# A change to a kernel

A Trainium2 kernel in raw Bass. Each change is traced through the code before it is run; then its result is given, and at the end why.

## The inputs

From the reference program:

~~~python
D_MODEL = 1024
BATCH = 1
SEQ = 256
DEPTH = 1
N_MEM = 256
EPS = 1e-6
FOX_HEADS = 8
FOX_HEAD_DIM = 64
FOX_WIDTH = FOX_HEADS * FOX_HEAD_DIM
Q_BLOCK = 128
GDN_HEADS = 4
GDN_HEAD_DIM = 128
GDN_WIDTH = GDN_HEADS * GDN_HEAD_DIM
CONV_WIDTH = 4
CHUNK = 64
MIX_WIDTH = FOX_WIDTH + GDN_WIDTH
IN_PROJ_SIZES = (FOX_WIDTH, FOX_WIDTH, FOX_WIDTH, FOX_HEADS,
                 GDN_WIDTH, GDN_WIDTH, GDN_WIDTH, GDN_WIDTH, GDN_HEADS, GDN_HEADS)
IN_PROJ_WIDTH = sum(IN_PROJ_SIZES)
SPLIT_POINTS = tuple(np.cumsum(IN_PROJ_SIZES)[:-1].tolist())
MEM_HEADS = 4
MEM_HEAD_DIM = D_MODEL // MEM_HEADS
D_FF = 2816
FFN_RESIDUAL_WEIGHT = 0.5
CONV_WIDTH_2 = D_MODEL
CONV_TAPS = 31
DIFF_HEADS = 8
DIFF_HEAD_DIM = 64
DIFF_V_DIM = 2 * DIFF_HEAD_DIM
QK_WIDTH = DIFF_HEADS * 2 * DIFF_HEAD_DIM
ATTN_WIDTH = DIFF_HEADS * DIFF_V_DIM
ROPE_THETA = 500000.0
ROPE_DIM = DIFF_HEAD_DIM // 4
IN_SIZES = (CONV_WIDTH_2, CONV_WIDTH_2, QK_WIDTH, QK_WIDTH, ATTN_WIDTH, D_MODEL, D_MODEL)
def setup_inputs(seed=0):
    out = dict(first_inputs(seed))
    for name, value in second_inputs(seed + 1).items():
        if name != "x":
            out[name + "_2"] = value
    return out
def setup_inputs(seed=0):
    import zlib
    import numpy as np
    out = dict(_drawn_inputs(seed))
    spreads = {}
    factors = {'ffn1_post_norm': 3.338,
     'gdn_out_norm': 3.304,
     'mix_post_norm': 2.901,
     'mem_pre_norm': 3.858,
     'mem_kv_norm': 2.733,
     'mem_post_norm': 3.343,
     'ffn2_pre_norm': 4.346,
     'ffn2_post_norm': 6.842,
     'norm1_g_2': 6.874,
     'conv_dw_b_2': 64.0,
     'conv_ln_g_2': 43.695,
     'conv_ln_b_2': 64.0,
     'b_pw2_2': 64.0,
     'q_norm_g_2': 8.0,
     'k_norm_g_2': 8.0,
     'lambda_q1_2': 64.0,
     'lambda_k1_2': 64.0,
     'lambda_q2_2': 8.0,
     'lambda_k2_2': 8.0,
     'subln_g_2': 39.775,
     'norm2_g_2': 6.784,
     'router_bias_2': 8.0}
    for name, (base, spread) in spreads.items():
        noise = np.random.default_rng([zlib.crc32(name.encode()), seed]).standard_normal(out[name].shape)
        drawn = base * np.exp(spread * noise) if base else spread * noise
        out[name] = __import__('jax').numpy.asarray(drawn.astype(out[name].dtype))
    for name, factor in factors.items():
        out[name] = (out[name] * factor).astype(out[name].dtype)
    return out
~~~

## The kernel

This version passes the check below. Parts that the changes do not touch are left out, as marked.

~~~python
from contextlib import ExitStack
import math
import numpy as np
import concourse.bass as bass
from concourse import mybir
F32 = mybir.dt.float32
F32R = mybir.dt.float32r
I32 = mybir.dt.int32
ALU = mybir.AluOpType
ACT = mybir.ActivationFunctionType
AX = mybir.AxisListType
P = 128
D = 1024
DC = D // P
S = 256
T = S // P
# ... lines 17 to 20 left out
N_EXP = 64
NS = 4
SLOT = DC * 512 + 2 * D
# ... lines 24 to 29 left out
class Steps:
    def __init__(self, eng, own):
        self.eng, self.own, self.count = eng, own, {}
    def __call__(self, ins, sem=None):
        sem = self.own if sem is None else sem
        self.count[sem.name] = self.count.get(sem.name, 0) + 1
        ins.then_inc(sem, 1)
        self.eng.wait_ge(sem, self.count[sem.name])
class Queue:
    def __init__(self, eng, full, free):
        self.eng, self.full, self.free, self.n = eng, full, free, 0
    def fill(self):
        if self.n >= 8:
            self.eng.wait_ge(self.free, self.n - 7)
        self.n += 1
        return (self.n - 1) % 8
    def take(self):
        self.n += 1
        self.eng.wait_ge(self.full, self.n)
        return (self.n - 1) % 8
    def emptied(self):
        if self.n:
            self.eng.wait_ge(self.free, self.n)
class Banks:
    def __init__(self, eng, full, free, banks):
        self.eng, self.full, self.free, self.banks, self.n = eng, full, free, banks, 0
    def fill(self):
        if self.n >= len(self.banks):
            self.eng.wait_ge(self.free, self.n - len(self.banks) + 1)
        self.n += 1
        return self.banks[(self.n - 1) % len(self.banks)]
    def take(self):
        self.n += 1
        self.eng.wait_ge(self.full, self.n)
        return self.banks[(self.n - 1) % len(self.banks)]
    def emptied(self):
        self.eng.wait_ge(self.free, self.n)
# ... lines 67 to 79 left out
def program(nc, A, out, ctx):
    sems = {}
    def sem(name):
        if name not in sems:
            sems[name] = ctx.enter_context(nc.semaphore(name))
        return sems[name]
    def sb(name, shape, dt=F32):
        return ctx.enter_context(nc.sbuf_tensor(name, shape, dt))
    ring = [sb(f"ring{i}", [P, SLOT]) for i in range(NS)]
    wide = [r[:, 0:DC * 512].rearrange("p (c n) -> p c n", c=DC) for r in ring]
    down = [r[:, DC * 512:SLOT].rearrange("p (f n) -> p f n", f=2) for r in ring]
    h = sb("h", [P, T, D])
    xn = sb("xn", [P, T, D])
    xT = sb("xT", [P, DC, S])
    ident = sb("ident", [P, P])
    tri1 = sb("tri1", [P, 2 * P])
    tri, ones = tri1[:, 0:P], tri1[:, P:2 * P]
# ... lines 97 to 101 left out
    earlier = sb("earlier", [P, 8, 8])
    eps = sb("eps", [P, 1])
    eps4 = sb("eps4", [P, 1])
    stat = sb("stat", [P, 32])
    sm = sb("sm", [P, 528])
# ... lines 107 to 109 left out
    ps = [ctx.enter_context(nc.psum_tensor(f"bank{i}", [P, 512], F32)) for i in range(8)]
    hybrid_gates = nc.dram_tensor("hybrid_gates", [2, P, T, D], F32).ap()
    def view(t, start, shape):
        v = t[:, start:start + int(np.prod(shape))]
        names = "abcd"[:len(shape)]
        if len(shape) > 1:
            v = v.rearrange(f"p ({' '.join(names)}) -> p {' '.join(names)}",
                            **{k: s for k, s in zip(names, shape)})
        return v
# ... lines 119 to 122 left out
    def every(ap, *shape):
        for _ in shape:
            ap = ap.unsqueeze(1)
        return ap.to_broadcast([ap.shape[0], *shape, ap.shape[-1]])
    def along(ap, n):
        ap = ap.unsqueeze(len(ap.shape))
        return ap.to_broadcast([*ap.shape[:-1], n])
    psum_full, psum_free = sem("psum_full"), sem("psum_free")
# ... lines 131 to 144 left out
    class Pe:
# ... lines 146 to 155 left out
        def get(self):
            self.sets += 1
            self.eng.wait_ge(operands_set, self.sets)
        def leave_out(self, n):
            self.q.n += n
            self.eng.sem_inc(psum_full, n)
        def released(self):
            release.append((psum_full, self.q.n))
    class Vec:
# ... lines 165 to 170 left out
        def ask(self):
            self.eng.sem_inc(scalar_in, 1)
        def answer(self):
            self.outs += 1
            self.eng.wait_ge(scalar_out, self.outs)
        def hand(self):
            b = self.q.take()
            handed.append((b, self.q.n))
            return b
        def pass_on(self, n):
            for _ in range(n):
                self.q.n += 1
                passed.append(((self.q.n - 1) % 8, self.q.n))
            self.do.count[psum_free.name] = self.do.count.get(psum_free.name, 0) + n
        def taken_back(self):
            self.eng.wait_ge(psum_free, self.do.count[psum_free.name])
        def give_back(self, n):
            self.eng.sem_inc(psum_free, n)
            self.do.count[psum_free.name] = self.do.count.get(psum_free.name, 0) + n
# ... lines 190 to 197 left out
    class Act:
# ... lines 199 to 203 left out
        def get(self):
            self.ins += 1
            self.eng.wait_ge(scalar_in, self.ins)
        def put(self):
            self.eng.sem_inc(scalar_out, 1)
        def take(self):
            b, full = passed[self.own]
            self.own += 1
            self.eng.wait_ge(psum_full, full)
            return b
        def taken(self):
            self.eng.wait_ge(psum_free, passed[self.own - 1][1])
# ... lines 216 to 218 left out
        def hand(self):
            self.hands += 1
            return handed[self.hands - 1]
        def full(self, hand):
            self.eng.wait_ge(psum_full, hand[1])
            return ps[hand[0]]
# ... lines 225 to 287 left out
    def vec_to_features_shared(v, dst, chunks, gain=None, shift=None):
        for c in range(0, chunks, 2):
# ... lines 290 to 295 left out
            else:
                for k in range(2):
                    one = slice(c + k, c + k + 1)
                    more = (None, ALU.mult) if shift is None else \
# ... lines 300 to 302 left out
            ins.then_inc(psum_free, 1)
            v.do.count[psum_free.name] += 1
        v.taken_back()
    def act_to_features(a, dst, chunks, gain=None, shift=None):
        for c in range(2, chunks, 4):
            b = a.take()
            if gain is None:
                a.eng.activation(dst[:, c:c + 2, :], view(ps[b], 0, (2, S)), ACT.Copy)\
                 .then_inc(psum_free, 1)
            else:
                for k in range(2):
                    one = slice(c + k, c + k + 1)
                    how, more = (ACT.Copy, {}) if shift is None else \
# ... lines 316 to 318 left out
                ins.then_inc(psum_free, 1)
    def pe_tiles_to_features(pe, src, chunks):
        banks = [pe.q.fill() for _ in range(0, chunks, 2)]
        full = pe.q.n
        for t in range(T):
            pe.get()
            for c in range(chunks):
# ... lines 326 to 330 left out
                if t == T - 1 and c % 2:
                    ins.then_inc(psum_full, 1)
        pe.mods_before = None
    def pe_to_features(pe, src, chunks):
        for c in range(0, chunks, 2):
# ... lines 336 to 340 left out
            ins.then_inc(psum_full, 1)
# ... lines 342 to 344 left out
    def pe_tokens(pe, lhs, n=512, bias=None):
        w = wide[pe.slot()]
        for t in range(T):
# ... lines 348 to 353 left out
            ins.then_inc(psum_full, 1)
        pe.released()
    def pe_features(pe, rhs):
        w = wide[pe.slot()]
        for f in range(0, 4, 2):
# ... lines 359 to 364 left out
            ins.then_inc(psum_full, 1)
# ... lines 366 to 382 left out
    class Sp:
        def __init__(self, eng):
            self.eng, self.block = eng, 0
        def load(self, parts):
# ... lines 387 to 390 left out
            pairs = parts(b % NS)
# ... lines 392 to 430 left out
        for k, hand in enumerate(got):
# ... lines 432 to 449 left out
    def pe_ff(pe, tag, n):
# ... lines 451 to 468 left out
        for a, j in rounds(pe.eng, n, PEEL):
# ... lines 470 to 472 left out
            for f in range(2):
                pe.eng.wait_ge(low_set[f], b + 1)
                bank = ps[4 + 2 * (a % 2) + f]
                for k in range(2):
                    for c in range(DC):
                        if a == f == k == c % 2 == 0:
                            pe.get()
                        for i, (w, x) in enumerate(PAIRS):
                            ins = pe.eng.matmul(bank[:, k * S:(k + 1) * S],
# ... lines 482 to 484 left out
                                                skip_group_check=True)
# ... lines 486 to 498 left out
    def vec_cut_first(v, tag, base, p):
        high_set, low_set = ff_weight_sems(tag)
        v.eng.wait_ge(high_set[p], 1)
        v.eng.tensor_tensor(ff_w[p][1][:], raw_piece(base % NS, p), ff_w[p][0][:].bitcast(F32),
                            ALU.subtract).then_inc(low_set[p], 1)
    def act_ff(ac, tag, n, base):
        gu_full, silu_set, hidden_set, down_done = ff_sems(tag)
        high_set, _ = ff_weight_sems(tag)
        def cut(a, j, p):
            s = (base + a) % NS
            high = last_down[0] if p == 2 and a == n - 1 else ff_w[p][0]
            ac.eng.activation(high[:], raw_piece(s, p), ACT.Copy).then_inc(high_set[p], 1)
        def arrived(a, j):
            ac.eng.wait_ge(loaded[(base + a) % NS], 16 * LOADS * ((base + a) // NS + 1 + j))
        for a, j in rounds(ac.eng, n, PEEL):
            b = a + NS * j
            more = a + 1 < n
# ... lines 516 to 530 left out
    def vec_ff(v, tag, n, base):
# ... lines 532 to 534 left out
        def cut(a, j, p):
            v.eng.wait_ge(high_set[p], a + NS * j + 1)
            high, low = last_down if p == 2 and a == n - 1 else ff_w[p]
            v.eng.tensor_tensor(low[:], raw_piece((base + a) % NS, p),
                                high[:].bitcast(F32), ALU.subtract).then_inc(low_set[p], 1)
# ... lines 540 to 641 left out
    def pe_mod_parts(pe, full, fill):
        for n in range(2):
# ... lines 644 to 650 left out
            ins.then_inc(full, 1)
# ... lines 652 to 709 left out
    def mixer():
# ... lines 711 to 806 left out
        def pe_part(pe):
# ... lines 808 to 854 left out
            def scores(t):
# ... lines 856 to 1068 left out
            def product(half):
                for n in range(2):
                    for t in range(T):
                        for c in range(4 * half, 4 * half + 4):
                            ins = mm(ps[banks[2 * n + t]][:], xT[:, c, t * P:(t + 1) * P],
                                     w[n][:, c, :], start=c == 0, stop=c == DC - 1,
                                     skip_group_check=True)
                        if half:
                            ins.then_inc(psum_full, 1)
# ... lines 1078 to 1091 left out
        def vec_part(v):
            e, do, wait = v.eng, v.do, v.eng.wait_ge
            tt, ts, cp = e.tensor_tensor, e.tensor_scalar, e.tensor_copy
# ... lines 1095 to 1212 left out
            for t in range(T):
                kw = (t + 1) * P
                for heads in bank_heads(t, FH):
                    b = mine.take()
                    of = slice(heads[0], heads[-1] + 1, 2)
# ... lines 1218 to 1381 left out
    def memory():
# ... lines 1383 to 1393 left out
        def mem_rows():
            flat = ring[mem_block[0] % NS][:]
# ... lines 1396 to 1398 left out
        def pe_transposes(pe, to):
            left = list(range(0, DC, 2))
            def bank():
# ... lines 1402 to 1412 left out
                ins.then_inc(to.full, 1)
# ... lines 1414 to 1448 left out
        def pe_part(pe):
# ... lines 1450 to 1458 left out
            def last_values(t):
# ... lines 1460 to 1463 left out
                ins.then_inc(psum_full, 1)
# ... lines 1465 to 1473 left out
            for t in range(T):
                for hd in range(0, MH, 2):
# ... lines 1476 to 1481 left out
                    ins.then_inc(psum_full, 1)
# ... lines 1483 to 1487 left out
            for t in range(T):
                pe.get()
                for hd in range(0, MH, 2):
# ... lines 1491 to 1496 left out
                    ins.then_inc(psum_full, 1)
# ... lines 1498 to 1500 left out
            for c in range(0, DC, 2):
# ... lines 1502 to 1507 left out
                ins.then_inc(psum_full, 1)
# ... lines 1509 to 1514 left out
            def take(dst, n):
                for c in range(0, DC, 2):
                    b = v.q.take()
                    do(e.tensor_copy(dst[:, c:c + 2, :], view(ps[b], 0, (2, S))), psum_free)
# ... lines 1519 to 1603 left out
    def hybrid():
# ... lines 1605 to 1673 left out
        def pe_part(pe):
# ... lines 1675 to 1682 left out
            def features(to):
                w = wide[pe.slot()]
                for f in range(0, 4, 2):
# ... lines 1686 to 1691 left out
                    ins.then_inc(to.full, 1)
                release.append((to.full, to.n))
            def tokens(to, w, lhs, t, bias=None):
# ... lines 1695 to 1700 left out
                ins.then_inc(to.full, 1)
# ... lines 1702 to 1714 left out
            def to_features(to, src):
                for c in range(0, DC, 2):
# ... lines 1717 to 1721 left out
                    ins.then_inc(to.full, 1)
            def scores(t):
# ... lines 1724 to 1753 left out
            def y_features(t):
                wait(y_set, t + 1)
                src = y_attn[:, t].rearrange("p (q c) -> p c q", c=DC)
                for c0, to in ((0, to_vec), (4, to_act)):
# ... lines 1758 to 1760 left out
                    ins.then_inc(to.full, 1)
# ... lines 1762 to 1824 left out
        def vec_part(v):
            e, do = v.eng, v.do
            tt, ts, cp, stt = e.tensor_tensor, e.tensor_scalar, e.tensor_copy, \
# ... lines 1828 to 1842 left out
            left = 2 * math.pi
# ... lines 1844 to 1901 left out
            for i in range(2 * T):
# ... lines 1903 to 1911 left out
                do(tt(x1, x1, rot_b[:, i], ALU.subtract))
                do(tt(x2, x2, rot_a[:, i], ALU.add))
            e.sem_inc(qk_ready, 1)
            v.answer()
# ... lines 1916 to 1920 left out
            for c in range(0, HEADS, 2):
                b = mine.take()
                do(cp(qT[:, c:c + 2, :], view(ps[b], 0, (2, S))), vec_free)
            e.sem_inc(qT_set, 1)
            wait(gate_stored, 32)
            for t in range(T):
                for maps in bank_heads(t, MAPS):
# ... lines 1928 to 1930 left out
                    if t:
                        do(cp(dst[:, :, 0:P], got[:, :, 0:P]))
                    do(tt(dst[:, :, t * P:], got[:, :, t * P:], every(causal[:], len(maps)),
                          ALU.add), vec_free)
            for t in range(T):
                do(e.tensor_reduce(mx[:, t], tiles[t], AX.X, ALU.max))
                do(ts(mx[:, t], mx[:, t], -HD ** -0.5, None, ALU.mult))
                v.ask()
            def weigh(t):
# ... lines 1940 to 1942 left out
                do(tt(tiles[t], tiles[t], along(den[:, t], kw), ALU.mult))
                do(tt(tiles[t][:, 0::2, :], tiles[t][:, 0::2, :], tiles[t][:, 1::2, :], ALU.add))
                e.sem_inc(soft_set, 1)
            def keys(t):
                for i in range(0, HEADS * (t + 1), 4):
                    b = mine.take()
                    do(cp(softT[:, i:i + 4, :], view(ps[b], 0, (4, P))), vec_free)
                e.sem_inc(softT_set, 1)
            heads = [y_attn[:, t].rearrange("p (h d) -> p h d", h=HEADS) for t in range(T)]
            def attended(t):
                for c in range(0, D, 512):
                    b = mine.take()
                    do(cp(y_attn[:, t, c:c + 512], ps[b][:]), vec_free)
# ... lines 1956 to 1958 left out
                v.ask()
            def sub_norm(t):
                v.answer()
                do(e.reciprocal(oss[:, t], oss[:, t]))
                do(ts(oss[:, t], oss[:, t], 1.0 - LAMBDA0, None, ALU.mult))
                do(tt(heads[t], heads[t], along(oss[:, t], P), ALU.mult))
                do(tt(heads[t], heads[t], every(sub_g, HEADS), ALU.mult))
# ... lines 1966 to 1974 left out
            def y_features(t):
                b = mine.take()
                do(cp(xT[:, 0:4, t * P:(t + 1) * P], view(ps[b], 0, (4, P))), vec_free)
                e.sem_inc(y_vec, 1)
            for t in range(T):
                v.answer()
                weigh(t)
            keys(0)
            v.ask()
# ... lines 1984 to 1997 left out
            def product(t):
# ... lines 1999 to 2005 left out
                v.ask()
# ... lines 2007 to 2011 left out
        def act_part(a):
            f, do = a.eng.activation, a.do
            act_norm(a, h)
            act_to_features(a, xT, DC, modT[:, 0], modT[:, 1])
            a.get()
            do(f(lam[:, 0:2], lam[:, 0:2], ACT.Exp))
            do(f(trig, ang, ACT.Sin))
            a.put()
            wait = a.eng.wait_ge
            mine = Banks(a.eng, act_full, act_free, ACT_BANKS)
            def evict(dst, src, how=ACT.Copy, **more):
                do(f(dst, src, how, **more), act_free)
            for c in range(0, DC, 2):
                b = mine.take()
                do(f(acc[:, c:c + 2, :], view(ps[b], 0, (2, S)), ACT.Sigmoid), sig_set)
                a.eng.sem_inc(act_free, 1)
                do.count[act_free.name] = do.count.get(act_free.name, 0) + 1
# ... lines 2029 to 2044 left out
            def gates(dst, n):
                for t in range(T):
                    b = mine.take()
                    evict(dst[:, t, n * 512:(n + 1) * 512], ps[b][:], ACT.Sigmoid)
            conv_tokens(0)
            value_columns(0)
            a.get()
            do(f(ss, ss, ACT.Sqrt, bias=eps[:], scale=1.0 / HD))
            a.put()
            value_columns(1)
            conv_tokens(1)
            a.get()
# ... lines 2057 to 2059 left out
            do(f(var, var, ACT.Sqrt, bias=eps[:], scale=1.0 / D))
            a.put()
# ... lines 2062 to 2081 left out
            def exps(t):
                a.get()
# ... lines 2084 to 2086 left out
                a.put()
# ... lines 2088 to 2092 left out
            a.get()
            wait(gate_stored, 32)
            a.eng.dma_start(gate_conv, hybrid_gates[0]).then_inc(gate_back, 16)
            a.get()
            do(f(oss[:, 0], oss[:, 0], ACT.Sqrt, bias=eps[:], scale=1.0 / P))
            a.put()
            a.get()
            do(f(oss[:, 1], oss[:, 1], ACT.Sqrt, bias=eps[:], scale=1.0 / P))
            a.put()
            for t in range(T):
                b = mine.take()
                evict(xT[:, 4:8, t * P:(t + 1) * P], view(ps[b], 0, (4, P)))
# ... lines 2105 to 2118 left out
    def experts():
        GROUPS, PER, TOP_GROUPS, SCALE = 8, 8, 4, 2.5
        SEATS, LANES, STEPS = 32, 4, 32
        COLS = LANES * STEPS
        NOCT = STEPS // 2
# ... lines 2124 to 2141 left out
        turn, e = carve(e, T, COLS)
        turn64, e = carve(e, T, N_EXP)
        seat, e = carve(e, T, COLS, 2)
        count1, e = carve(e, P)
        token1, e = carve(e, S)
        own, e = carve(e, 2, 2)
        sh_sg, e = carve(e, 2, S)
        sh_hid, e = carve(e, 2, S)
        router, e = carve(e, DC, N_EXP)
        gate2 = gainb[1][:]
        s2, b2 = modT[:, 2], modT[:, 3]
        gates, e = carve(e, T, N_EXP)
        scores, e = carve(e, T, N_EXP)
        choice, e = carve(e, T, N_EXP)
        left, e = carve(e, T, N_EXP)
        best, e = carve(e, T, GROUPS, 8)
        more, e = carve(e, T, GROUPS, GROUPS)
        bias64, e = carve(e, N_EXP)
        parts_F, e = carve(e, 2, 512)
        assert e <= BIAS0
        ties, x = carve(tables0, N_EXP)
        order, x = carve(x, N_EXP)
        number, x = carve(x, N_EXP + 2)
# ... lines 2165 to 2172 left out
        gsum, rank, total = view(sm, 0, (T, GROUPS)), view(sm, 16, (T, GROUPS)), \
            view(sm, 32, (T,))
        upto, since, share, start = view(sm, 40, (4,)), view(sm, 44, (1,)), view(sm, 45, (2,)), \
            view(sm, 47, (2, 2))
        rows = view(sm, 64, (2 * COLS,))
        FIELD = 64
        expert_at = sb("step_experts", [1, STEPS], I32)
        fresh = sb("step_new_lanes", [1, STEPS], I32)
        word = sb("step_word", [1, STEPS])
        packed = [x[:].rearrange("p a b -> p (a b)").rearrange("p (c n) -> p c n", c=DC)
                  for x in (xn, xT)]
        router_loaded = sem("router_loaded")
        tokens_high_set, tokens_low_set = sem("tokens_high_set"), sem("tokens_low_set")
        shared_full, shared_silu = sem("shared_gu_full"), sem("shared_silu_set")
        shared_hid, shared_done = sem("shared_hidden_set"), sem("shared_down_done")
        gate2_parts_set = sem("gate2_parts_set")
        mask_set, counts_full, rank_full = sem("expert_mask_set"), sem("counts_full"), \
            sem("expert_rank_full")
# ... lines 2191 to 2196 stand in the diff
        own_full, own_set, seated_set = sem("own_full"), sem("own_set"), sem("seated_set")
        gu_full = sem("step_gu_full")
        silu_set, hid_set = sem("step_silu_set"), sem("step_hid_set")
        hidT_full, hidT_set = sem("step_hidT_full"), sem("step_hidT_set")
        y_full, y_high_set, y_low_set = sem("step_y_full"), sem("y_high_set"), sem("y_low_set")
        routed_done = sem("routed_done")
# ... lines 2203 to 2209 left out
        def pool_part(eng, g, load_bias):
# ... lines 2211 to 2217 left out
            eng.dma_start(router, weight("w_router_2").rearrange("(p c) n -> p c n", c=DC))\
               .then_inc(router_loaded, 16)
            eng.dma_start(bias64, A["router_bias_2"][0].partition_broadcast(P))\
               .then_inc(router_loaded, 16)
        def pe_part(pe):
            mm, tr, wait = pe.eng.matmul, pe.eng.transpose, pe.eng.wait_ge
            for _ in pe_mod_parts(pe, psum_full, pe.q.fill):
                pe.released()
# ... lines 2226 to 2249 stand in the diff
                for c in range(DC):
                    at = slice((2 * k + f) * P, (2 * k + f + 1) * P)
                    ins = mm(ps[4 + f][:, k * S:(k + 1) * S], wide[s][:, c, at], xT[:, c, :],
# ... lines 2253 to 2264 stand in the diff
                for n in range(2):
                    c = 2 * k + n
                    for t in range(T):
                        for x, part in enumerate((tok_high, tok_low)):
                            ins = mm(bank[:, n * 256:(n + 1) * 256], part[:, t, c, :],
                                     picks[q % 2][:, t].rearrange("p m s -> p (m s)"),
                                     start=t == 0 and x == 0, stop=t == T - 1 and x == 1)
                ins.then_inc(pick_full, 1)
            def owners(i):
                for t in range(T):
                    for g in range(LANES):
                        ins = mm(ps[4 + i % 2][SEATS * g:SEATS * (g + 1), 256:258],
                                 picks[i // 2 % 2][:, t, LANES * (i % 2) + g, :].bitcast(F32),
                                 seat[:, t, LANES * i + g, :], start=t == 0, stop=t == T - 1)
                ins.then_inc(own_full, 1)
            def scatter(i, t):
                wait(y_low_set, 2 * (i + 1))
                wait(seated_set, i + 1)
                for n in range(2):
                    for part in (y_high, y_low):
                        mm(ps[2 * t + n][:], seated[i % 2][:, t * P:(t + 1) * P], part[:, n, :],
# ... lines 2286 to 2291 stand in the diff
            for t in range(T):
# ... lines 2293 to 2301 stand in the diff
               stop=True).then_inc(order_full, 1)
# ... lines 2303 to 2318 stand in the diff
                at = slice(t * P, (t + 1) * P)
                mm(ps[6][:, at], turnT[few, at], now, start=True, stop=False)
                mm(ps[6][:, at], ones[few], shift, start=False, stop=True)
# ... lines 2322 to 2331 stand in the diff
            wait(picks_set, 1)
            owners(0)
            for k in range(4):
                if k >= 2:
                    wait(packed_set, k - 1)
                pick(0, k)
            lanes = [slot_of(g) for g in range(LANES)]
            for i in range(STEPS):
                q, half = i // 2, i % 2
                more = q + 1 < NOCT
                wait(packed_set, 4 * (q + 1))
                wait(own_set, i + 1)
                for part in range(4):
                    wait(gu_in[part], 16 * LANES * (i + 1))
                    for c in range(PIECE_C * part, PIECE_C * (part + 1)):
                        for g, s in enumerate(lanes):
                            at = half * P + g * SEATS
                            ins = mm(ps[4 + half][SEATS * g:SEATS * (g + 1), :],
                                     packed[q % 2][:, c, at:at + SEATS], wide[s][:, c, :],
                                     start=c == 0, stop=c == DC - 1, skip_group_check=True)
# ... lines 2352 to 2354 left out
                if more:
# ... lines 2356 to 2362 left out
                if more:
# ... lines 2364 to 2370 left out
                for n in range(2):
                    if more:
                        wait(packed_set, 4 * (q + 1) + 2 * half + n + 1)
                    for j in range(2):
                        for g, s in enumerate(lanes):
                            r = slice(SEATS * g, SEATS * (g + 1))
                            ins = mm(ps[6 + n][r, :], hidT[:, j, r],
                                     down[s][:, j, n * 512:(n + 1) * 512],
                                     start=j == 0, stop=j == 1, skip_group_check=True)
                    ins.then_inc(y_full, 1)
            wait(seated_set, STEPS)
            for n in range(2):
                wait(y_low_set, 2 * STEPS - 1 + n)
                for t in range(T):
                    for part in (y_high, y_low):
                        ins = mm(ps[2 * t + n][:],
                                 seated[(STEPS - 1) % 2][:, t * P:(t + 1) * P], part[:, n, :],
                                 start=False, stop=part is y_low, skip_group_check=True)
                    if n or t:
                        ins.then_inc(routed_done, 1)
        def vec_part(v):
            e, do, wait = v.eng, v.do, v.eng.wait_ge
            tt, ts, cp = e.tensor_tensor, e.tensor_scalar, e.tensor_copy
            v.pass_on(2)
            vec_norm_tile(v, h, 1)
            v.feed()
            v.ask()
            vec_to_features_shared(v, xT, DC, s2, b2)
            v.feed()
# ... lines 2400 to 2436 stand in the diff
            do(ts(number[few], ps[7][few, 128:194], 1.0 / SEATS, 0.5 - 0.5 / SEATS, ALU.mult,
                  ALU.add))
            do(ts(number[few], number[few], ROUND, None, ALU.add))
            do(ts(number[few], number[few], -ROUND, None, ALU.add))
            do(e.scalar_tensor_tensor(ties[few], number[few, 0:N_EXP], of, tri[few, few],
                                      ALU.is_equal, ALU.mult))
# ... lines 2443 to 2465 stand in the diff
            do(tt(gates, scores, left, ALU.mult))
            do(e.tensor_reduce(total, gates, AX.X, ALU.add))
            do(e.reciprocal(total, total))
            do(ts(total, total, SCALE, None, ALU.mult))
            do(tt(gates, gates, along(total, N_EXP), ALU.mult), gates_set)
            wait(experts_full, 1)
            do(cp(rows[0:1], ps[7][0:1, 256:512]))
            first, second = rows[0:1, 0:COLS], rows[0:1, COLS:2 * COLS]
# ... lines 2474 to 2480 left out
            do(tt(second, first, second, ALU.subtract))
            do(ts(first, first, -1.0, 0.0, ALU.add, ALU.max))
            pack_lanes(expert_at, first, float(FIELD))
            do(ts(second, second, 0.0, None, ALU.not_equal))
            pack_lanes(fresh, second, 2.0)
            do(tt(again[few], block[few, 0], block[few, 1], ALU.is_equal))
            do(ts(offset[few], block[few, 0], since[few], -float(SEATS), ALU.subtract, ALU.mult))
            do(e.scalar_tensor_tensor(offset[few], again[few], -4.0 * S, offset[few],
                                      ALU.mult, ALU.add))
            do(tt(offset[few], offset[few], blocks[few, 0], ALU.mult))
# ... lines 2491 to 2496 stand in the diff
                    do(tt(picks[q % 2][:, t], every(count1[:, 0:SEATS], 2 * LANES),
                          along(turn[:, t, at], SEATS), ALU.is_equal),
                       picks_set if t == T - 1 else None)
            def seats(i):
                wait(own_full, i + 1)
                do(cp(own[:, i % 2], ps[4 + i % 2][:, 256:258]), own_set)
                do(ts(seated[i % 2][:], token1, own[:, i % 2, 0:1], None, ALU.is_equal),
                   seated_set)
            wait(seats_full, 1)
# ... lines 2506 to 2514 stand in the diff
                half = i % 2
                wait(silu_set, i + 1)
                do(e.scalar_tensor_tensor(hid, ps[4 + half][:, 256:512], own[:, half, 1:2], sg,
                                          ALU.mult, ALU.mult), hid_set)
                wait(hidT_full, i + 1)
                do(cp(hidT, view(ps[4 + half], 0, (2, P))), hidT_set)
# ... lines 2521 to 2524 left out
                for n in range(2):
                    wait(y_high_set, 2 * i + n + 1)
                    do(tt(y_low[:, n, :], ps[6 + n][:], y_high[:, n, :].bitcast(F32),
                          ALU.subtract), y_low_set)
            vec_gated_product(v, ff_bank, gate2, routed_done)
        def act_part(a):
            f, do, wait = a.eng.activation, a.do, a.eng.wait_ge
            act_norm(a, h)
            for n in range(2):
                do(f(parts_F[:, n, :], ps[a.take()][:], ACT.Copy), gate2_parts_set)
                a.eng.sem_inc(psum_free, 1)
            a.get()
# ... lines 2537 to 2547 stand in the diff
            def pack(n):
                q, k = n // 4, n % 4
                wait(pick_full, n + 1)
                for c in range(2 * k, 2 * k + 2):
                    lo = c % 2 * 256
# ... lines 2553 to 2557 left out
            for i in range(STEPS):
# ... lines 2559 to 2564 left out
                for n in range(2):
                    wait(y_full, 2 * i + n + 1)
                    do(f(y_high[:, n, :], ps[6 + n][:], ACT.Copy), y_high_set)
        def sp_part(sp):
# ... lines 2569 to 2574 left out
            sp.load(lambda s: [(wide[s][:, 0:4, :], sg_[:, 0:4, :]),
                               (wide[s][:, 4:8, :], sg_[:, 4:8, :]), (down[s], sd)])
            def number_at(x, top):
                return sp.eng.value_load(x, min_val=0, max_val=top)
            def piece(g, x, k, **how):
                at = slice(PIECE_C * k, PIECE_C * (k + 1))
                sp.eng.dma_start(wide[slot_of(g)][:, at, :].unsqueeze(1),
                                 gu[bass.ds(x, 1), :, at, :].rearrange("e p c n -> p e c n"),
                                 **how).then_inc(gu_in[k], 16)
            def last(g, x, **how):
                sp.eng.dma_start(down[slot_of(g)].unsqueeze(1),
# ... lines 2586 to 2592 left out
            for g, x in enumerate(here):
# ... lines 2594 to 2596 left out
            for g, x in enumerate(here):
                last(g, x)
            for i in range(1, STEPS):
# ... lines 2600 to 2602 left out
                here = [(x, (new if g == 0 else new >> g) & 1)
                        for g, x in enumerate(experts_of(i))]
                for k in range(4):
                    wait(gu_read[k], i)
                    for g, (x, new) in enumerate(here):
                        piece(g, x, k, cond=new)
                wait(y_full, 2 * i)
                for g, (x, new) in enumerate(here):
# ... lines 2611 to 2617 left out
    def _(eng):
        pe = Pe(eng)
        eng.wait_ge(consts, 1)
        for i, (pe_part, _, _, _) in enumerate(stages):
# ... lines 2622 to 2626 left out
    def _(eng):
# ... lines 2628 to 2630 left out
        for i, (_, vec_part, _, _) in enumerate(stages):
# ... lines 2632 to 2636 left out
    def _(eng):
# ... lines 2638 to 2641 left out
        for i, (_, _, act_part, _) in enumerate(stages):
# ... lines 2643 to 2646 left out
        for t in range(T):
            a.get()
# ... lines 2649 to 2652 left out
    def _(eng):
# ... lines 2654 to 2659 left out
        g(eng.memset(eps[:], EPS))
# ... lines 2661 to 2668 left out
        select(tri, [[1, P]], 0, -1, ALU.is_ge, 0.0)
# ... lines 2670 to 2680 left out
        g(eng.memset(earlier[:], 1.0))
        select(earlier[:], [[1, 8], [-1, 8]], 0, 0, ALU.is_gt, 0.0)
        g(eng.memset(levels[:], 0.0))
        for k in range(LEVELS):
# ... lines 2685 to 2688 left out
            select(part, [[2 * w, P // (2 * w)], [0, w]], w, -1, ALU.is_gt, 0.0)
# ... lines 2690 to 2693 left out
        for k, name in enumerate(gain_order):
# ... lines 2695 to 2726 left out
~~~

## The check

Each version is built for the chip and then run in the instruction-level simulator with its race detector on. The run must end, and the outputs must be finite and agree with the reference within bounds. A version can fail by a data race, a semaphore race, a deadlock, NaN or inf, wrong values, a read of memory that it has not written, or a refusal by the build. The simulator fills memory that was never written with NaN and refuses most reads of bytes that still belong to an earlier tile.

## Change 1, to the kernel above

~~~diff
--- before.py
+++ after.py
@@ -2191,6 +2191,8 @@
         order_set, order_full = sem("expert_order_set"), sem("expert_order_full")
         blocks_set, experts_full, experts_set = sem("blocks_set"), sem("block_experts_full"), \
             sem("block_experts_set")
+        scores_set, logits_read = sem("router_scores_set"), sem("router_bank_read")
+        starts = sb("lane_starts", [P, 4])
         turns_set, gates_set, tables_full = sem("turns_set"), sem("gates_set"), sem("tables_full")
         tables_set, seats_full = sem("tables_set"), sem("block_seats_full")
         picks_set, pick_full, packed_set = sem("picks_set"), sem("pick_full"), sem("packed_set")
@@ -2226,24 +2228,25 @@
             for left_by in ring_left:
                 wait(*left_by)
             pe_tiles_to_features(pe, strided(xn), DC)
-            pe.get()
-            wait(router_loaded, 32)
-            b = pe.q.fill()
-            for t in range(T):
-                for c in range(DC):
-                    ins = mm(ps[b][:, t * N_EXP:(t + 1) * N_EXP], xT[:, c, t * P:(t + 1) * P],
-                             router[:, c, :], start=c == 0, stop=c == DC - 1)
-            mm(ps[b][:, 128:256], ones, tri, start=True, stop=True)
-            ins = mm(ps[b][:, 256:258], tri, ones[:, 0:2], start=True, stop=True)
-            ins.then_inc(psum_full, 1)
-            for n in range(2):
+            def gate2_rows(n):
                 wait(gate2_parts_set, n + 1)
                 b = pe.q.fill()
                 mm(ps[b][:], ident[:, GATE2 + 1:GATE2 + 2].to_broadcast([P, P]),
                    bias_rows[:, n * 512:(n + 1) * 512], start=True, stop=False)
                 mm(ps[b][:], group_heads[:].to_broadcast([P, P]), parts_F[:, n, :], start=False,
                    stop=True).then_inc(psum_full, 1)
-            pe.q.emptied()
+            gate2_rows(0)
+            pe.get()
+            wait(router_loaded, 32)
+            b = pe.q.fill()
+            mm(ps[b][:, 128:256], ones, tri, start=True, stop=True)
+            mm(ps[b][:, 256:258], tri, ones[:, 0:2], start=True, stop=True)
+            for t in range(T):
+                for c in range(DC):
+                    ins = mm(ps[b][:, t * N_EXP:(t + 1) * N_EXP], xT[:, c, t * P:(t + 1) * P],
+                             router[:, c, :], start=c == 0, stop=c == DC - 1)
+            ins.then_inc(psum_full, 1)
+            gate2_rows(1)
             base.append(pe.block)
             s = pe.slot()
             def shared_gu(f, k):
@@ -2253,12 +2256,11 @@
                              start=c == 0, stop=c == DC - 1)
                 if k:
                     ins.then_inc(shared_full, 1)
-            def shared_down(t):
-                for f in range(2):
-                    for n in range(2):
-                        ins = mm(ps[2 * t + n][:], sh_hid[:, f, t * P:(t + 1) * P],
-                                 down[s][:, f, n * 512:(n + 1) * 512], start=f == 0, stop=False,
-                                 skip_group_check=True)
+            def shared_down(t, f):
+                for n in range(2):
+                    ins = mm(ps[2 * t + n][:], sh_hid[:, f, t * P:(t + 1) * P],
+                             down[s][:, f, n * 512:(n + 1) * 512], start=f == 0, stop=False,
+                             skip_group_check=True)
                 return ins
             def pick(q, k):
                 bank = ps[6 + k % 2]
@@ -2286,6 +2288,8 @@
                            start=False, stop=False, skip_group_check=True)
             few = slice(0, N_EXP)
             shared_gu(0, 0)
+            shared_gu(1, 0)
+            pe.q.emptied()
             wait(mask_set, 1)
             for t in range(T):
                 mm(ps[7][:, 128:192], ones, left[:, t], start=t == 0, stop=t == T - 1)
@@ -2293,9 +2297,9 @@
                 ins = mm(ps[7][few, 192:194], left[:, t], ones[:, 0:2], start=t == 0,
                          stop=t == T - 1)
             ins.then_inc(counts_full, 1)
-            mm(ps[5][:, 0:64], tri, left[:, 0], start=True, stop=True)
-            mm(ps[5][:, 64:128], tri, left[:, 1], start=True, stop=False)
-            mm(ps[5][:, 64:128], ones, left[:, 0], start=False, stop=True).then_inc(rank_full, 1)
+            mm(ps[3][:, 0:64], tri, left[:, 0], start=True, stop=True)
+            mm(ps[3][:, 64:128], tri, left[:, 1], start=True, stop=False)
+            mm(ps[3][:, 64:128], ones, left[:, 0], start=False, stop=True).then_inc(rank_full, 1)
             wait(order_set, 1)
             mm(ps[7][few, 200:202], order[few], number[few, N_EXP:N_EXP + 2], start=True, stop=True)
             mm(ps[7][few, 202:204], ones[few, few], number[few, N_EXP:N_EXP + 2], start=True,
@@ -2303,16 +2307,18 @@
             wait(turns_set, 1)
             for t in range(T):
                 tr(ps[6][few, t * P:(t + 1) * P], turn64[:, t], ident[:])
+            shared_gu(0, 1)
             wait(blocks_set, 1)
             mm(ps[7][0:32, 256:512], seat[few, 0, 0, 0:1].to_broadcast([N_EXP, 32]),
                blocks[few].rearrange("p a b c -> p (a b c)"), start=True, stop=True)\
                 .then_inc(experts_full, 1)
-            shared_gu(0, 1)
             wait(gates_set, 1)
             for t in range(T):
                 ins = tr(ps[6][few, S + t * P:S + (t + 1) * P], gates[:, t, :], ident[:])
             ins.then_inc(tables_full, 1)
-            shared_gu(1, 0)
+            shared_gu(1, 1)
+            wait(shared_hid, 1)
+            shared_down(0, 0)
             wait(tables_set, 1)
             now, shift = (x.rearrange("p b c -> p (b c)") for x in (blocks[few, 0], offset[few]))
             for t in range(T):
@@ -2322,10 +2328,10 @@
                 ins = mm(ps[6][:, S + t * P:S + (t + 1) * P], gatesT[few, at], now, start=True,
                          stop=True)
             ins.then_inc(seats_full, 1)
-            shared_gu(1, 1)
+            shared_down(1, 0)
             wait(shared_hid, 2)
-            shared_down(0)
-            shared_down(1).then_inc(shared_done, 1)
+            shared_down(0, 1)
+            shared_down(1, 1).then_inc(shared_done, 1)
             release.append((shared_done, 1))
             wait(tokens_high_set, 1)
             wait(tokens_low_set, 1)
@@ -2400,37 +2406,49 @@
             wait(tokens_high_set, 1)
             do(tt(tok_low[:], xn[:].rearrange("p t (q c) -> p t c q", c=DC),
                   tok_high[:].bitcast(F32), ALU.subtract), tokens_low_set)
-            b = v.q.take()
-            do(cp(left, view(ps[b], 0, (T, N_EXP))))
-            do(cp(count1, ps[b][:, 128:256]))
-            do(cp(seat[:, 0, :, 0], ps[b][:, 256:257].to_broadcast([P, COLS])), psum_free)
-            v.pass_on(2)
-            v.ask()
-            do(cp(token1[:, 0:P], count1))
-            do(ts(token1[:, P:S], count1, float(P), None, ALU.add))
-            do(ts(seat[:, 1, :, 0], seat[:, 0, :, 0], float(P), None, ALU.add))
-            v.answer()
+            v.pass_on(1)
+            logits = v.hand()
+            v.pass_on(1)
+            for i, at in enumerate((-1.0, -2.0, float(COLS), COLS + 1.0)):
+                do(e.memset(starts[:, i:i + 1], at))
             wait(router_loaded, 32)
+            wait(scores_set, 1)
             do(tt(choice, scores, every(bias64, T), ALU.add))
-            for t in range(T):
-                for g_ in range(GROUPS):
-                    do(e.max(best[:, t, g_, :], choice[:, t, g_ * PER:(g_ + 1) * PER]))
-            do(tt(gsum, best[:, :, :, 0], best[:, :, :, 1], ALU.add))
-            for t in range(T):
-                mine, other = along(gsum[:, t], GROUPS), every(gsum[:, t], GROUPS)
-                do(tt(more[:, t], other, mine, ALU.is_equal))
-                do(tt(more[:, t], more[:, t], earlier[:], ALU.mult))
-                do(tt(left[:, t].rearrange("p (a b) -> p a b", a=GROUPS), other, mine, ALU.is_gt))
-                do(tt(more[:, t], more[:, t],
-                      left[:, t].rearrange("p (a b) -> p a b", a=GROUPS), ALU.add))
+            pairs = choice.rearrange("p t (g e) -> p (t g) e", g=GROUPS)
+            high4, low4 = (view(best.rearrange("p t g e -> p (t g e)"), i * 64, (T * GROUPS, 4))
+                           for i in range(2))
+            flat = more.rearrange("p t a b -> p (t a b)")
+            high2, mid2, low2 = (view(flat, i * 32, (T * GROUPS, 2)) for i in range(3))
+            high1, mid1, low1 = (view(sm, 64 + i * 16, (T * GROUPS,)) for i in range(3))
+            do(tt(high4, pairs[:, :, 0:4], pairs[:, :, 4:8], ALU.max))
+            do(tt(low4, pairs[:, :, 0:4], pairs[:, :, 4:8], ALU.min))
+            do(tt(high2, high4[:, :, 0:2], high4[:, :, 2:4], ALU.max))
+            do(tt(mid2, high4[:, :, 0:2], high4[:, :, 2:4], ALU.min))
+            do(tt(low2, low4[:, :, 0:2], low4[:, :, 2:4], ALU.max))
+            do(tt(low2, low2, mid2, ALU.max))
+            do(tt(high1, high2[:, :, 0], high2[:, :, 1], ALU.max))
+            do(tt(mid1, high2[:, :, 0], high2[:, :, 1], ALU.min))
+            do(tt(low1, low2[:, :, 0], low2[:, :, 1], ALU.max))
+            do(tt(low1, low1, mid1, ALU.max))
+            do(tt(gsum.rearrange("p t g -> p (t g)"), high1, low1, ALU.add))
+            mine = along(gsum, GROUPS)
+            other = gsum.unsqueeze(2).to_broadcast([P, T, GROUPS, GROUPS])
+            before = earlier[:].unsqueeze(1).to_broadcast([P, T, GROUPS, GROUPS])
+            larger = left.rearrange("p t (a b) -> p t a b", a=GROUPS)
+            do(tt(more, other, mine, ALU.is_equal))
+            do(tt(more, more, before, ALU.mult))
+            do(tt(larger, other, mine, ALU.is_gt))
+            do(tt(more, more, larger, ALU.add))
             do(e.tensor_reduce(rank, more, AX.X, ALU.add))
             do(ts(rank, rank, TOP_GROUPS - 0.5, NEG, ALU.is_gt, ALU.mult))
-            for t in range(T):
-                by_group = choice[:, t].rearrange("p (g e) -> p g e", g=GROUPS)
-                do(tt(by_group, by_group, along(rank[:, t], PER), ALU.add))
+            do(tt(pairs, pairs, along(rank.rearrange("p t g -> p (t g)"), PER), ALU.add))
+            for t in range(T):
                 do(e.max(best[:, t, 0, :], choice[:, t]))
                 do(e.match_replace(left[:, t], best[:, t, 0, :], choice[:, t], 2 * NEG))
             do(tt(left, left, choice, ALU.not_equal), mask_set)
+            do(cp(count1, ps[logits][:, 128:256]))
+            do(cp(seat[:, 0, :, 0], ps[logits][:, 256:257].to_broadcast([P, COLS])), logits_read)
+            v.give_back(1)
             few = slice(0, N_EXP)
             of = number[few, N_EXP:N_EXP + 1]
             wait(counts_full, 1)
@@ -2443,23 +2461,23 @@
             do(e.scalar_tensor_tensor(order[few], number[few, 0:N_EXP], of, ties[few],
                                       ALU.is_lt, ALU.add), order_set)
             wait(rank_full, 1)
-            do(tt(turn64, view(ps[5], 0, (T, N_EXP)), left, ALU.mult), turns_set)
+            do(tt(turn64, view(ps[3], 0, (T, N_EXP)), left, ALU.mult), turns_set)
             wait(order_full, 1)
             do(cp(upto[few], ps[7][few, 200:204]))
             for x, per in enumerate((1.0, -1.0)):
                 do(ts(share[few, x:x + 1], upto[few, 2:3], per / COLS, None, ALU.mult))
-            do(tt(since[few], upto[few, 0:1], of, ALU.subtract))
+            do(ts(start[few].rearrange("p b x -> p (b x)"), starts[few], share[few, 0:1],
+                  0.5 / COLS - 0.5, ALU.mult, ALU.add))
             for x in range(2):
                 for back in range(2):
                     lanes = slice(2 * back, 2 * back + 2)
-                    do(ts(start[few, x, back:back + 1], share[few, 0:1],
-                          COLS + x if back else -1.0 - x, 0.5 / COLS - 0.5, ALU.mult, ALU.add))
                     do(ts(block[few, x, :, lanes],
                           count1[few, 0:2 * STEPS].rearrange("p (g s) -> p s g", g=2),
-                          share[few, back:back + 1], start[few, x, back:back + 1], ALU.mult,
+                          share[few, back:back + 1], start[few, back, x:x + 1], ALU.mult,
                           ALU.add))
             do(ts(block[few], block[few], ROUND, None, ALU.add))
             do(ts(block[few], block[few], -ROUND, None, ALU.add))
+            do(tt(since[few], upto[few, 0:1], of, ALU.subtract))
             do(ts(under[few], block[few], upto[few, 0:1], None, ALU.is_lt))
             do(e.scalar_tensor_tensor(blocks[few], block[few], since[few], under[few],
                                       ALU.is_ge, ALU.mult), blocks_set)
@@ -2491,6 +2509,12 @@
             wait(tables_full, 1)
             do(cp(turnT[few], ps[6][few, 0:S]))
             do(cp(gatesT[few], ps[6][few, S:2 * S]), tables_set)
+            do(cp(token1[:, 0:P], count1))
+            do(ts(token1[:, P:S], count1, float(P), None, ALU.add))
+            do(ts(seat[:, 1, :, 0], seat[:, 0, :, 0], float(P), None, ALU.add))
+            for f in range(2):
+                wait(shared_silu, f + 1)
+                do(tt(sh_hid[:, f], sh_sg[:, f], ps[4 + f][:, S:2 * S], ALU.mult), shared_hid)
             def choose(q):
                 at = slice(2 * LANES * q, 2 * LANES * (q + 1))
                 for t in range(T):
@@ -2506,9 +2530,6 @@
             do(cp(turn, view(ps[6], 0, (T, COLS))))
             do(cp(seat[:, :, :, 1], view(ps[6], S, (T, COLS))))
             choose(0)
-            for f in range(2):
-                wait(shared_silu, f + 1)
-                do(tt(sh_hid[:, f], sh_sg[:, f], ps[4 + f][:, S:2 * S], ALU.mult), shared_hid)
             choose(1)
             seats(0)
             for i in range(STEPS):
@@ -2537,11 +2558,12 @@
             act_to_features(a, xT, DC, s2, b2)
             do(f(tok_high[:], xn[:].rearrange("p t (q c) -> p t c q", c=DC), ACT.Copy),
                tokens_high_set)
-            a.get()
-            do(f(scores, left, ACT.Sigmoid))
-            a.put()
+            def gate2_rows(n):
+                f(gate2[:, n * 512:(n + 1) * 512], ps[a.take()][:], ACT.Copy).then_inc(psum_free, 1)
+            do(f(stat[:, 30:31], eps[:], ACT.Sigmoid))
+            do(f(scores, view(a.full(a.hand()), 0, (T, N_EXP)), ACT.Sigmoid), scores_set)
             for n in range(2):
-                f(gate2[:, n * 512:(n + 1) * 512], ps[a.take()][:], ACT.Copy).then_inc(psum_free, 1)
+                gate2_rows(n)
             for k in range(2):
                 wait(shared_full, k + 1)
                 do(f(sh_sg[:, k], ps[4 + k][:, 0:S], ACT.Silu), shared_silu)
~~~

### Trace

1. Hunks in order.
   - Setup: semaphores `scores_set`, `logits_read`; SBUF `starts` [P,4].
   - PE front: gate2 row 0, the router bank, gate2 row 1; `emptied` leaves this place. `shared_down(t, f)` is split by f.
   - PE middle: `shared_gu(1, 0)` (bank 5) moves ahead of `emptied`; the rank product goes from bank 5 to bank 3; `shared_gu(0, 1)`, `shared_gu(1, 1)` and the four down pieces (banks 0..3) are spread out.
   - Vector: router bank handed to Scalar; new top-two tree in `best`, `more`, `sm[64:112]`; 4-D group compare; `count1`, `seat` copied after `mask_set`; `turn64` from bank 3; `start` in one op; `token1`, `seat[:,1]` and the `sh_hid` loop earlier.
   - Scalar: Sigmoid into `stat[:,30:31]`, then `scores` straight from PSUM; gate2 evictions afterwards.

2. Queue numbers. Let Q fills precede the stage. Mod parts are Q+1, Q+2 and the four feature banks Q+3..Q+6. New: gate2 row 0 = Q+7, router = Q+8, gate2 row 1 = Q+9. Vector: `v.pass_on(1)` records Q+7, `v.hand()` takes Q+8 and waits `psum_full` >= Q+8, `v.pass_on(1)` records Q+9. Scalar waits Q+8 through `a.full(a.hand())`, then takes Q+7 and Q+9. Banks and numbers agree on all three engines.

3. Free counts. Releases are Q+7 and Q+9 by Scalar, Q+8 by `v.give_back(1)`. The Vector count goes +1, +1, +1, equal to three. The only wait in this range is `pe.q.emptied()` at Q+9, which needs all three, so release order does not matter. Fill Q+9 waits for only Q+1, long since met. `give_back` is a sequencer increment; the reads before it are `do(...)` steps, each waited for, the last on `logits_read`. Closed.

4. Removed handshake: one `v.ask`, one `v.answer`, one `a.get`, one `a.put`. Both directions lose exactly one, so later counts stay matched. What replaces them? Scalar reads the bank after `psum_full`; Vector reads `scores` after `wait(scores_set, 1)`, and reads the same bank only later, so no two engines read it together. `gate2` is now written without the ask, yet after Q+8, which follows the PE `pe.get()` fed by Vector after `taken_back`. Closed by that chain.

5. Router bank content. `ones`/`tri` products come first, then 0:64 and 64:128. Each `start=True` clears written-bits of the whole bank, as the Trainium skill's PSUM page says, but never the data, and every group is complete before the next start. The increment sits on the last matmul; matmuls complete in order. Correct.

6. Does `shared_gu` before `emptied` overwrite a bank still in use? Fills Q+1..Q+6 are released before the router fill is used: `pe.get()` depends on Vector's `v.taken_back()`. Still live can be banks (Q+6)%8, (Q+7)%8 and Q%8. `shared_gu(0, 0)` writes bank 4 and `shared_gu(1, 0)` bank 5. A clash needs Q%8 in {4,5,6,7}. Q comes from earlier stages, whose fills are left out in part; with Q%8 = 0 the live banks are 6, 7, 0. The printed lines show no clash, and do not exclude one. This stays open.

7. Bank 3 for rank: written after `emptied` and `wait(mask_set, 1)`. Vector reads it into `turn64`, then `turns_set`; PE waits `turns_set` before anything else touches bank 3. `shared_down(1, 0)` starts banks 2 and 3 much later with f == 0, and f = 1 adds with no start. Between them no start lands in banks 0..3. `shared_down(0, 0)` does the same for banks 0, 1. Sums are complete.

8. Bank 4/5 halves: k=0 and k=1 are sequential finished groups. `shared_full` rises at (0,1) and (1,1); Scalar reads bank 4, then 5. While Scalar or Vector reads bank 4, PE writes bank 5. `owners(0)` writes bank 4 after `picks_set`, which Vector gives after both `sh_hid` steps. Ordered.

9. Deadlock question: PE at `wait(shared_hid, 1)` needs Vector past `tables_full` (already incremented) and Scalar's silu 0 (`shared_full` 1, earlier). For f=1 Vector needs `shared_full` 2, from `shared_gu(1, 1)`, which is issued before that PE wait. `wait(tables_set, 1)` was met before Vector's loop. `seats_full` needs nothing later of Vector. The earlier `emptied` needs Vector's copy after `mask_set`, which itself waits on no PE work after the router bank. Scalar's gate2 evictions need only Q+9. No cycle.

10. Top-two tree. For eight values: `high4`/`low4` are max/min of i and i+4. `high2` is the largest of each four; `low2 = max(low2, mid2)` the second. `high1` is the maximum and `low1 = max(low1, mid1)` the second, ties included. Sum of first and second as before. Sizes: `best` 128 = 64+64, `more` 128 >= 96, `sm` 64..111 against 528; `rows` starts there too but is written only after `experts_full`. `gsum` 0..15 and `rank` 16..31 are untouched by it.

11. 4-D compare: `mine[t,a,b] = gsum[t,a]`, `other[t,a,b] = gsum[t,b]`, as before per t. Three free dims on tensor_tensor: the DVE page names three 3-D patterns, and `tok_low` already uses `p t c q`, an unmergeable three-dim read. `choice` merges t and g with steps 64 and 8, legal.

12. `starts` = -1, -2, 128, 129; viewed as [back, x], this equals `-1.0 - x` and `COLS + x`. Readers use `start[few, back, x:x+1]`. Written by memset before use. `share` is computed before. `since` now follows the rounding but precedes `blocks` and `offset`.

13. `count1` and `seat[:,0]` are written before `block` uses `count1` and before `blocks_set`; `token1` and `seat[:,1]` before `choose(0)` and thus before `owners` and `seated`. `stat[:,30:31]` is written by Scalar from the constant `eps`; Vector's norm has ended by then, since features depend on it, and later Vector use follows `scores_set`.

14. `gate2_rows(0)` no longer stands behind `router_loaded`. That semaphore is raised by the router and bias64 transfers in the printed lines; `parts_F` is guarded by `gate2_parts_set`. The loads of `bias_rows` are left out, but its guard is not shown to be `router_loaded`.

15. Weighing: arithmetic, handshakes and semaphores close. The riskiest access is `shared_gu` into banks 4 and 5 before `emptied`; bank arithmetic closes it only for Q%8 in 0..3. If it fails, it is an unordered PSUM access. The moved rank bank fits a deliberate bank plan. The forecast is a pass.

Verdict before the run: it passes the check (chance of passing: 75 in 100).

### Result

The version passed the check. It also gave the right result on a Trainium2 chip.

## Why change 1 passed

A near version failed with a semaphore race:

~~~text
SemaphoreRace: Activation (I-11356) increments semaphore 101:psum_free from 62 to 63 and is not ordered after DVE (I-9544)'s wait for it >= 62, which can be met by DVE (I-9539) (incremented it to 59), DVE (I-9542) (incremented it to 61) and also by DVE (I-9539) (incremented it to 59) and this update: on hardware the wait may pass after either.
~~~

From that version to this one:

~~~diff
--- before.py
+++ after.py
@@ -2408,5 +2408,5 @@
                   tok_high[:].bitcast(F32), ALU.subtract), tokens_low_set)
             v.pass_on(1)
-            logits = v.hand(); print("BANK",logits)
+            logits = v.hand()
             v.pass_on(1)
             for i, at in enumerate((-1.0, -2.0, float(COLS), COLS + 1.0)):
@@ -2561,8 +2561,8 @@
             def gate2_rows(n):
                 f(gate2[:, n * 512:(n + 1) * 512], ps[a.take()][:], ACT.Copy).then_inc(psum_free, 1)
-            gate2_rows(0)
             do(f(stat[:, 30:31], eps[:], ACT.Sigmoid))
             do(f(scores, view(a.full(a.hand()), 0, (T, N_EXP)), ACT.Sigmoid), scores_set)
-            gate2_rows(1)
+            for n in range(2):
+                gate2_rows(n)
             for k in range(2):
                 wait(shared_full, k + 1)
~~~

The place that could most easily have broken is the count of `psum_free` around `v.taken_back()` in `vec_to_features_shared`. That wait needs Vector's two feature releases and Scalar's two. The message gives its value as 62, with Vector's at 59 and 61, so Q = 56 and gate2 row 0 is release 63.

PE now issues `gate2_rows(0)` before `pe.get()`, so Q+7 can be full while Vector is still at that wait. In the near version Scalar ran `gate2_rows(0)` straight away. Its increment from 62 to 63 could stand in for one of Vector's own unfinished increments, and the wait could pass early, ahead of `v.feed()`. That is the named pair.

The passing version first runs `a.full(a.hand())`, which waits `psum_full` for Q+8 = 64. PE raises that after `pe.get()`, which needs Vector's `v.feed()` after `v.taken_back()`. Both gate2 releases therefore come after the wait. Vector's release of the router bank is later in its own program. The kernel before the change issued the gate2 rows after `pe.get()` and evicted them after `a.get()`.

The deciding rule comes from the message: an increment that can meet a wait in place of another, and is not ordered after that wait, is a semaphore race. The near version's effect on the chip is not run.

The trace in hindsight. Step 4 decided it: Q+8 "follows the PE `pe.get()` fed by Vector after `taken_back`". It used this chain for the write of `gate2`, not for the semaphore.
Step 3 is false: "The only wait in this range is `pe.q.emptied()`", "so release order does not matter". Vector's `taken_back` at Q+6 = 62 may still be pending when Q+7 is full, and release order is what failed nearby.
Step 1 is false where it lists `token1` and `seat[:,1]` as "earlier": the diff moves both later, from before the group choice to after `tables_set`; only the `sh_hid` loop moves earlier.
Step 6's doubt closes with Q = 56: the live banks are 6, 7 and 0. Step 14 rested on left-out loads of `bias_rows`; the pass showed no fault there. Step 15 ranked the wrong access as riskiest.

To carry over. When a release of a shared counting semaphore moves earlier on one engine, list every wait on that count still pending on other engines that the new increment can meet in place of another, and find the chain that puts the new increment after each of them.
